# Opening and closing of the trunk kernel rescheduled: bf16-packed pooling bands, a fixed load order at the start, a new mixer step order, and last-layer sums kept in PSUM

A Trainium2 kernel in Tile, reviewed for correctness before it was run.

## The reference

~~~python
import jax, jax.numpy as jnp
from jax import lax
import numpy as np
D_MODEL = 1024
BATCH = 1
SEQ = 512
DEPTH = 2
N_A = DEPTH // 2
N_B = DEPTH - N_A
POOL_WINDOWS = (2, 4, 8, 16)
POOL_GROUPS = len(POOL_WINDOWS)
GC = D_MODEL // POOL_GROUPS
N_HEADS = 16
HEAD_DIM = D_MODEL // N_HEADS
D_FF = 4 * D_MODEL
Q_BLOCK = 128
EPS = 1e-6
kernel_name = "yoco_pool_stickbreak_trunk"
def rms_norm(x, g):
    xf = x.astype(jnp.float32)
    y = xf * lax.rsqrt(jnp.mean(xf * xf, axis=-1, keepdims=True) + EPS)
    return (y * g.astype(jnp.float32)).astype(x.dtype)
def pool_mixer(h, w_grp, scale):
    B, S, D = h.shape
    hf = h.astype(jnp.float32)
    cp = jnp.concatenate([jnp.zeros((B, 1, D), jnp.float32), lax.cumsum(hf, axis=1)], axis=1)
    pos = jnp.arange(S, dtype=jnp.int32)
    outs = []
    for g, w in enumerate(POOL_WINDOWS):
        sl = slice(g * GC, (g + 1) * GC)
        upper = cp[:, 1:, sl]
        lower = jnp.concatenate([jnp.zeros((B, w - 1, GC), jnp.float32), cp[:, :S + 1 - w, sl]], axis=1)
        count = jnp.minimum(pos + 1, w).astype(jnp.float32)[None, :, None]
        outs.append((upper - lower) / count - hf[:, :, sl])
    y = jnp.stack(outs, axis=2)
    y = jnp.einsum('bsgc,gcd->bsgd', y, w_grp.astype(jnp.float32)).reshape(B, S, D)
    return (y * scale.astype(jnp.float32)).astype(h.dtype)
def stick_breaking_attention(q, k, v):
    S = q.shape[2]
    inv_sqrt_d = 1.0 / float(np.sqrt(HEAD_DIM))
    outs = []
    for i in range(S // Q_BLOCK):
        kv_len = (i + 1) * Q_BLOCK
        q_blk = q[:, :, i * Q_BLOCK:kv_len]
        k_blk = k[:, :, :kv_len]
        v_blk = v[:, :, :kv_len]
        z = jnp.einsum('bhqd,bhkd->bhqk', q_blk, k_blk,
                       preferred_element_type=jnp.float32) * inv_sqrt_d
        t_idx = i * Q_BLOCK + jnp.arange(Q_BLOCK, dtype=jnp.int32)[:, None]
        s_idx = jnp.arange(kv_len, dtype=jnp.int32)[None, :]
        mask = s_idx < t_idx
        log1m = jnp.where(mask, -jax.nn.softplus(z), 0.0)
        excl = lax.cumsum(log1m, axis=3, reverse=True) - log1m
        a = jnp.where(mask, jnp.exp(jax.nn.log_sigmoid(z) + excl), 0.0)
        outs.append(jnp.einsum('bhqk,bhkd->bhqd', a, v_blk.astype(jnp.float32)))
    return jnp.concatenate(outs, axis=2).astype(q.dtype)
def sq_relu_mlp(h, w_up, w_down):
    u = jnp.matmul(h, w_up)
    return jnp.matmul(jnp.square(jax.nn.relu(u)), w_down)
def setup_inputs(seed: int = 0) -> dict:
    key = jax.random.key(seed)
    ks = jax.random.split(key, 16)
    D, HD = D_MODEL, N_HEADS * HEAD_DIM
    nrm = lambda k, shape, fan_in: jax.random.normal(k, shape, jnp.float32) * (fan_in ** -0.5)
    gain = lambda k, shape: 1.0 + 0.05 * jax.random.normal(k, shape, jnp.float32)
    return {
        "x": jax.random.normal(ks[0], (BATCH, SEQ, D), jnp.float32),
        "pool_w": nrm(ks[1], (N_A, POOL_GROUPS, GC, GC), GC),
        "pool_scale": 0.5 + jax.random.uniform(ks[2], (N_A, D), jnp.float32),
        "w_q": nrm(ks[3], (N_B, D, HD), D),
        "w_kv": nrm(ks[4], (D, 2 * HD), D),
        "kv_norm_g": gain(ks[5], (D,)),
        "w_o": nrm(ks[6], (N_B, HD, D), HD),
        "w_up": nrm(ks[7], (DEPTH, D, D_FF), D),
        "w_down": nrm(ks[8], (DEPTH, D_FF, D), D_FF),
        "mix_pre_g": gain(ks[9], (DEPTH, D)),
        "mix_post_g": gain(ks[10], (DEPTH, D)),
        "mlp_pre_g": gain(ks[11], (DEPTH, D)),
        "mlp_post_g": gain(ks[12], (DEPTH, D)),
    }
def reference(x, pool_w, pool_scale, w_q, w_kv, kv_norm_g, w_o, w_up, w_down,
              mix_pre_g, mix_post_g, mlp_pre_g, mlp_post_g):
    B, S, D = x.shape
    HD = N_HEADS * HEAD_DIM
    k = v = None
    for layer in range(DEPTH):
        h = rms_norm(x, mix_pre_g[layer])
        if layer < N_A:
            m = pool_mixer(h, pool_w[layer], pool_scale[layer])
        else:
            j = layer - N_A
            q = jnp.matmul(h, w_q[j]).reshape(B, S, N_HEADS, HEAD_DIM).transpose(0, 2, 1, 3)
            o = stick_breaking_attention(q, k, v)
            m = jnp.matmul(o.transpose(0, 2, 1, 3).reshape(B, S, HD), w_o[j])
        x = x + rms_norm(m, mix_post_g[layer])
        h = rms_norm(x, mlp_pre_g[layer])
        x = x + rms_norm(sq_relu_mlp(h, w_up[layer], w_down[layer]), mlp_post_g[layer])
        if layer == N_A - 1:
            kv = jnp.matmul(rms_norm(x, kv_norm_g), w_kv).reshape(B, S, 2, N_HEADS, HEAD_DIM)
            k = kv[:, :, 0].transpose(0, 2, 1, 3)
            v = kv[:, :, 1].transpose(0, 2, 1, 3)
    return x
_drawn_inputs = setup_inputs
def setup_inputs(seed=0):
    import zlib
    import numpy as np
    out = dict(_drawn_inputs(seed))
    spreads = {}
    factors = {}
    for name, (base, spread) in spreads.items():
        noise = np.random.default_rng([zlib.crc32(name.encode()), seed]).standard_normal(out[name].shape)
        drawn = base * np.exp(spread * noise) if base else spread * noise
        out[name] = __import__('jax').numpy.asarray(drawn.astype(out[name].dtype))
    for name, factor in factors.items():
        out[name] = (out[name] * factor).astype(out[name].dtype)
    return out
~~~

## The kernel before

This version passed the check below.

Parts that the change does not touch are left out, as marked.

~~~python
from contextlib import ExitStack, nullcontext
from functools import partial
import numpy as np
import concourse.bass as bass
import concourse.tile as tile
from concourse import mybir
from concourse._compat import with_exitstack
F32 = mybir.dt.float32
F32R = mybir.dt.float32r
ACT = mybir.ActivationFunctionType
ALU = mybir.AluOpType
P = 128
D = 1024
S = 512
T = S // P
KC = D // P
FF = 4096
NJ = FF // P
GRP = 4
GROUPS = (2, 3, 3, 3, 3)
MOST = max(GROUPS)
HEADS = 16
HD = 64
PAIRS = HEADS // 2
WINDOWS = (2, 4, 8, 16)
EPS = 1e-6
TINY = 1e-24
TS = [slice(t * P, (t + 1) * P) for t in range(T)]
NS = [slice(0, 512), slice(512, 1024)]
SEG = {3: (0, 512), 2: (512, 384), 1: (896, 256), 0: (1152, 128)}
NSEG = 1280
MIX_ORDER = [
    (w[0], [int(w[1:])] if w[0] == "z" else [int(c) for c in w[1:]])
    for w in """z11 q00 r1 q01 v0 r0 q1 b0 v1 p00 b1 p01 p02 e0 e1 c01 c00 w0 w1 c02 p10 c10 q2 p12 q3 p11 m00 v2 s00 b2 c11 f10
    m01 v3 p21 p20 c12 s01 b3 c21 V0 p22 f11 c20 m10 g01 g00 m11 p32 c22 a00 i0 i2 a01 s10 f20 s11 k0 p31 S00 k2
    S01 p30 c30 g11 g10 V1 W0 a11 f21 a10 c32 n01 S11 m20 c31 n00 S10 f31 s20 m21 s21 W1 g20 g21 f30 V2 t01 n10
    t00 n11 h00 h01 m31 l01 a20 t10 s31 l00 h10 t11 m30 l10 h11 S20 i1 l11 g30 s30 a21 S21 V3 k1 W2 g31 a30 u0
    a31 i3 u1 n21 n20 S30 S31 W3 t21 n31 t20 u2 n30 t30 h20 k3 h21 t31 l21 h30 l20 l30 h31 l31 u3""".split()
]
ATT_ORDER = [
    (w[0], int(w[1]), [int(c) for c in w[2:]])
    for w in """H001 N2 H101 N3 H023 H123 P0 K12 S0 P1 T0 K23 S1 J2 A0 Q2 T1 K33 S2 J3 A1 Q3 V20 T2 V21 S3 A2 P4 V22 T3
    V23 S4 A3 P5 V30 T4 V31 S5 A4 V323 P6 O001 T5 O023 S6 A5 P7 T6 E1""".split()
]
SPLIT_ORDER = """v00 v01 k0 q0 k1 q1 v02 v03 k2 q2 k3 q3 k4 q4 v20 v21 k5 q5 k6 q6 v30 v31 k7 q7
    o2 o3 o4 o5 o6 o7""".split()
END_ORDER = [
    (w if w.startswith("d7") else w.rstrip("0123456789"), [int(c) for c in w if c.isdigit() and not w.startswith("d7")])
    for w in """D6 R0 R1 z1 z0 x01 z2 x00 x02 y02 sc0 A60 y01 y00 x11 oc60 A61 y11 x10 od60 E01 y10
    mu0 oc61 x12 E00 y12 od61 sc1 T00 hh6 T02 T01 ah00 O00 ah02 d7h ah01 O01 hl6 al02 F01 mu1 E11 ov01
    T11 al00 T10 ah11 al01 F11 ah10 al11 T12 A70 al10 ah12 d7l al12 ov00 A71 oc70 od70 O10 oc71 od71 F00
    ov10 hh7 O11 hl7 G01 ov11 G00 ev01 G11 ev00 s01 E10 ev11 s00 g01 s11 F10 V0 g00 G10 a01 O20 a00 S01
    ev10 S00 O21 ov20 s10 W0 g11 O30 V1 ov21 n01 g10 n00 t01 a11 t00 h01 O31 ov30 a10 S11 E20 ov31 i1
    l01 F20 S10 k1 G20 i0 W1 E21 ev20 R3 n11 k0 s20 F21 t11 h00 g20 G21 R2 E31 h11 l00 ev21 F31 n10 l11
    s21 t10 G31 h10 g21 V2 E30 ev31 a20 s31 F30 l10 S20 G30 a21 i2 u0 ev30 S21 s30 wt2 W2 H g31 g30 vt3 n20 V3 H
    u1 n21 a31 i3 a30 k2 S31 t20 S30 t21 wt3 W3 H h20 u2 l20 n31 k3 n30 h21 t31 t30 h31 l21 u3 h30 l31 l30""".split()
]
def last_steps(text):
    return [(w[0], [int(c) for c in w[1:]]) for w in text.split()]
MLP_ORDER = [
    last_steps("""p00012 p01012 p003 v00 s00 p013 v01 s01 g00 g01 V0 p100123 v10 s10 a00 S00 a01 S01 g10 W0
    p110123 v11 s11 g11 V1 n00 n01 p200123 v20 s20 a10 S10 a11 S11 g20 W1 p210123 v21 s21 g21 V2 n10 n11
    t00 t01 h00 h01 p300123 v30 s30 a20 a21 B t10 h10 S20 t11 h11 S21 W2 l00 l01 p310123 v31 s31 V3
    l10 l11 g30 g31 n20 n21 a30 S30 a31 S31 W3 n30 n31"""),
    last_steps("""p00012 p01012 p003 v00 s00 p013 v01 s01 g00 g01 V0 p100123 v10 s10 a00 a01 g10
    p110123 v11 s11 g11 V1 p200123 v20 s20 a10 a11 g20 p210123 v21 s21 g21 V2 p300123 v30 s30 g30
    p310123 v31 s31 a20 p320123 v32 s32 V3 a21 g31 g32 a30 a31 a32"""),
]
R_SCALE, R_MIX_POST0, R_MLP_PRE0, R_MLP_POST0, R_MIX_POST1, R_MLP_POST1 = range(6)
C_MIX_PRE0, C_KV, C_MIX_PRE1, C_MLP_PRE1 = range(4)
@with_exitstack
def trunk(ctx, tc, x, consts, grow, pw, wup, wdn, wq, wk, wv, wo, out):
    nc = tc.nc
    pool = lambda name, bufs=1, **kw: ctx.enter_context(tc.tile_pool(name=name, bufs=bufs, **kw))
# ... lines 75 to 84 left out
    def ps():
        return psum.tile([P, 512], F32, tag="ps", name=name("ps"))
    xt = [keep.tile([P, D], F32, tag=f"x{t}", name=f"x{t}") for t in range(T)]
    eye = keep.tile([P, P + 4 * KC], F32, tag="eye", name="eye")
    ident, gc = eye[:, :P], eye[:, P:]
    for n in NS:
        nc.sync.dma_start(xt[0][:, n], x[TS[0], n])
    mhalf = keep.tile([P, 1], F32, tag="mhalf", name="mhalf")
    nc.vector.memset(mhalf, -0.5)
    xn3 = work.tile([P, 3, D], F32, tag="xn3", name="xn3")
    turn = [0]
    def xn_tile():
        turn[0] += 1
        return xn3[:, turn[0] % 3]
    def spare_tile():
        return work.tile([P, D], F32, tag="spare", name=name("spare"))
    def gain_row(r, t=None):
        t = work.tile([P, D], F32, tag="grow", name=name("grow")) if t is None else t
        nc.sync.dma_start(t, grow[r : r + 1, :].broadcast_to((P, D)))
        return t
    behind, latest = {}, {}
    def weight(src, tiles, scaled=None, raw=None):
        if raw is None:
            raw = wts.tile([P, D], F32, tag="raw", bufs=2, name=name("raw"))
        nc.sync.dma_start(raw, src)
        def later(engine):
            return tc.issue_after(behind[engine].ins) if engine in behind else nullcontext()
        if scaled is not None:
            with later("pool"):
                scaled(raw)
        hi, lo = tiles
        with later("act"):
            nc.scalar.copy(hi, raw)
        with later("dve"):
            nc.vector.tensor_tensor(out=lo, in0=raw, in1=hi.bitcast(F32), op=ALU.subtract)
        return hi, lo
    def gains(lo, n):
        def scaled(raw):
            m = max(n, 4)
            for k in range(m):
                c, at = raw[:, k * D // m : (k + 1) * D // m], lo + k * n // m
                nc.scalar.mul(c, c, gc[:, at : at + 1])
        return scaled
    gate, queue, made, ahead, dn_pool, att_pool, dn_raw = [False], [], {}, 4, [None], [None], {}
    def want(key, src, scaled=None):
        queue.append((key, src, scaled))
    def place(k):
        if k[0] == "dn":
            return dn_pool[0].pop(0)
        if k == ("o", 6):
            both = att_pool[0].tile([P, 2, D], F32R, tag="v", bufs=2, name=name("w"))
        else:
            count[0] += 1
            fourth = k[0] in "vkqo" and count[0] % 4 == 0 or k[0] == "up" and k[2] == 1
            both = wts.tile([P, 2, D], F32R, tag="wx" if fourth else "w", bufs=1 if fourth else 3, name=name("w"))
        return [both[:, 0], both[:, 1]]
    apart, kept, going = [], {}, []
    def split_apart(mp):
        if going and going[0] is not None and going[0][1] == 3:
            k, _, raw, hi, _ = going.pop(0)
            kept[k] = dram.tile([2, P, D], F32, tag=f"kept{len(kept)}", name=name("kept"))
            for n, t in enumerate((hi.bitcast(F32), raw)):
                latest["sp"] = nc.sync.dma_start(kept[k][n], t)
        if apart:
            k, src, scaled = apart.pop(0)
            n = len(apart) % 5
            if n < 3:
                raw = mp.tile([P, D], F32, tag="apart", bufs=3, name=name("apart"))
            else:
                raw = spare_tile() if n == 3 else work.tile([P, D], F32, tag="grow", name=name("apart"))
# ... lines 155 to 186 left out
    for l in range(2):
# ... lines 188 to 213 left out
        for j in range(NJ - GRP, NJ):
            want(("dn", l, j), wdn[l, j])
    def split(src, hi, lo):
        latest["act"] = nc.scalar.copy(hi, src)
        latest["dve"] = nc.vector.tensor_tensor(out=lo, in0=src, in1=hi.bitcast(F32), op=ALU.subtract)
    def square_sum(src, junk, st, col):
        latest["act"] = nc.scalar.activation(junk, src, ACT.Square, scale=D**-0.5, accum_out=st[:, col : col + 1])
    def total(st, col, eps, op=ALU.add, engine=None):
        (engine or nc.gpsimd).tensor_scalar(
            out=st[:, col + 2 : col + 3], in0=st[:, col : col + 1], scalar1=st[:, col + 1 : col + 2],
            scalar2=eps, op0=ALU.add, op1=op,
        )
    def power(st, col):
        r = st[:, col + 3 : col + 4]
        latest["pool"] = nc.gpsimd.tensor_tensor(out=r, in0=st[:, col + 2 : col + 3], in1=mhalf, op=ALU.pow)
        return r
    def mm3(dst, ah, al, bh, bl, start, stop):
        nc.tensor.matmul(dst, ah, bh, start=start, stop=False)
        nc.tensor.matmul(dst, ah, bl, start=False, stop=False)
        nc.tensor.matmul(dst, al, bh, start=False, stop=stop)
    xnh = keep.tile([P, KC, S], F32R, tag="xnh", name="xnh")
    xnl = keep.tile([P, KC, S], F32R, tag="xnl", name="xnl")
    mlp_eps, normed_by, early = {}, {}, []
    class Update:
        def __init__(self, t, gpost, scaled, eps=EPS, gpre=None, final=False, xn=None, gcol=None):
            self.t, self.gpost, self.scaled, self.eps = t, gpost, scaled, eps
            self.gpre, self.gcol, self.final = gpre, gcol, final
            self.xn = xn_tile() if xn is None else xn
            self.st = keep.tile([P, 8], F32, tag=f"stat{t}", bufs=4, name=name("stat"))
            self.summed = False
            self.cuts = NS
            if final and t == T - 1:
                self.cuts, self.scaled = [NS[0], slice(512, 768), slice(768, 1024)], xn_tile()
        def squares_of(self, n, y):
            square_sum(y, self.xn[:, self.cuts[n]], self.st, (0, 1, 4)[n])
            if n == 1 and len(self.cuts) > 2:
                total(self.st, 0, self.eps)
        def product(self, n, y):
            cut = self.cuts[n]
            return nc.vector.tensor_tensor(out=self.scaled[:, cut], in0=y, in1=self.gpost[:, cut], op=ALU.mult)
        def first_total(self, engine=None):
            total(self.st, 0, self.eps, engine=engine)
            self.summed = True
        def first_rstd(self):
            if len(self.cuts) == 2:
                if not self.summed:
                    self.first_total()
            else:
                both = self.st[:, 2:3]
                nc.gpsimd.tensor_tensor(out=both, in0=both, in1=self.st[:, 4:5], op=ALU.add)
            self.summed = False
            self.r = power(self.st, 0)
        def add_part(self, n):
            x, cut = xt[self.t], self.cuts[n]
            latest["dve"] = nc.vector.scalar_tensor_tensor(
                out=x[:, cut], in0=self.scaled[:, cut], scalar=self.r, in1=x[:, cut], op0=ALU.mult, op1=ALU.add
            )
        def squares_of_x(self, n):
            cut = self.cuts[n]
            square_sum(xt[self.t][:, cut], self.xn[:, cut], self.st, 4 + n)
        def second_total(self, engine=None):
            if self.gpre is None and self.gcol is None:
                total(self.st, 4, EPS, engine=engine)
            else:
                total(self.st, 4, TINY, ALU.max, engine=engine)
            self.summed = True
        def rstd(self):
            normed_by[self.t] = self
            if not self.summed:
                self.second_total()
            self.r = power(self.st, 4)
        def homogeneous_eps(self):
            m, q, r = self.st[:, 6:7], self.st[:, 0:1], self.r
            e = mlp_eps[self.t] = keep.tile([P, 1], F32, tag=f"eps{self.t}", bufs=2, name=name("eps"))
            nc.vector.tensor_scalar(out=q, in0=m, scalar1=EPS, scalar2=r, op0=ALU.add, op1=ALU.mult)
            nc.vector.tensor_scalar(out=q, in0=q, scalar1=r, scalar2=None, op0=ALU.mult)
            nc.vector.scalar_tensor_tensor(out=e, in0=q, scalar=EPS, in1=q, op0=ALU.mult, op1=ALU.mult)
        def norm_part(self, n):
            src, dst = xt[self.t][:, n], self.xn[:, n]
            if self.gpre is None:
                latest["act"] = nc.scalar.mul(dst, src, self.r)
            else:
                latest["dve"] = nc.vector.scalar_tensor_tensor(
                    out=dst, in0=src, scalar=self.r, in1=self.gpre[:, n], op0=ALU.mult, op1=ALU.mult
                )
        def transposes(self, h):
# ... lines 300 to 315 left out
        def low(self, h, pt):
# ... lines 317 to 320 left out
            for c in range(4):
                k = self.gcol + 4 * h + c
                latest["dve"] = nc.vector.scalar_tensor_tensor(
                    out=lo[:, c], in0=v[:, c], scalar=gc[:, k : k + 1], in1=hi[:, c].bitcast(F32),
                    op0=ALU.mult, op1=ALU.subtract,
                )
        def transpose(self):
# ... lines 328 to 332 left out
    def need(*tiles):
        for t in tiles:
            if t in pending:
                pending.pop(t).transpose()
    def contract(lhs, w, y, first, tiles):
        last = len(lhs) - 1
        for t in tiles:
            for n in NS:
                pd = ps()
                for c, ((lh, ll), (wh, wl)) in enumerate(zip(lhs, w)):
                    mm3(pd, lh[:, TS[t]], ll[:, TS[t]], wh[:, n], wl[:, n], c == 0, c == last)
                part = y[t][:, n]
                if first:
                    nc.scalar.copy(part, pd)
                else:
                    nc.vector.tensor_tensor(out=part, in0=pd, in1=part, op=ALU.add)
            fill()
    def finish(l, lhs, w, y, update):
        ups = [update(t, y[t]) for t in range(T)]
        bank = {}
        def product(t, n, *cs):
            cut = ups[t].cuts[n]
            if (t, n) not in bank:
                bank[t, n] = ps()[:, : cut.stop - cut.start]
            for c in cs:
                (lh, ll), (wh, wl) = lhs[c], w[c]
                mm3(
                    bank[t, n], lh[:, TS[t]], ll[:, TS[t]], wh[:, cut], wl[:, cut], c == 0, c == len(lhs) - 1
                )
        def evacuate(t, n):
            part = y[t][:, ups[t].cuts[n]]
            nc.vector.tensor_tensor(out=part, in0=bank.pop((t, n)), in1=part, op=ALU.add)
        def add(t, n):
            ups[t].add_part(n)
            if l == 1:
                cut = ups[t].cuts[n]
                nc.sync.dma_start(out[TS[t], cut], xt[t][:, cut])
        def transposes(t, h):
            bank["t", t, h] = ups[t].transposes(h)
        steps = {
            "p": product, "v": evacuate, "a": add, "t": transposes, "B": lambda: behind.update(latest),
            "s": lambda t, n: ups[t].squares_of(n, y[t][:, ups[t].cuts[n]]),
            "g": lambda t, n: ups[t].product(n, y[t][:, ups[t].cuts[n]]),
            "V": lambda t: ups[t].first_rstd(), "S": lambda t, n: ups[t].squares_of_x(n),
            "W": lambda t: ups[t].rstd(), "n": lambda t, n: ups[t].norm_part(NS[n]),
            "h": lambda t, h: ups[t].high(h, bank["t", t, h]), "l": lambda t, h: ups[t].low(h, bank["t", t, h]),
        }
        on = mybir.EngineType
        with tc.manual_schedule(engines={on.PE, on.Activation, on.DVE, on.Pool}):
            for step, which in MLP_ORDER[l]:
                steps[step](*which)
# ... lines 384 to 386 left out
    def y_tiles():
        return [work.tile([P, D], F32, tag=f"y{t}", name=name(f"y{t}")) for t in range(T)]
    class Seven:
        PRODUCTS = (
            (0, "r11", "w11", 0, 0), (1, "s3", "t3", 1, 1), (0, "s2", "t2", 1, 0), (1, "r22", "t4", 1, 0),
            (0, "s1", "t1", 1, 1), (2, "r12", "w21", 0, 0), (0, "s4", "w22", 0, 1),
        )
        def __init__(self, l, first, n, mp):
            self.l, self.first, self.n, self.mp = l, first, n, mp
            self.banks, self.written, self.operands = {}, None, {}
        def load(self, second):
# ... lines 398 to 400 left out
            else:
                w = self.w1 = self.mp.tile([P, MOST, D], F32, tag="w1", name=name("w1"))
            src = wdn[self.l, self.first : self.first + 2 * n].rearrange("(n k) p d -> k p n d", k=2)
            nc.sync.dma_start(w[:, :n], src[1 if second else 0])
        def squares(self):
            self.r = self.mp.tile([P, 2, MOST, S], F32, tag="r", bufs=2, name=name("r"))
        def part(self, b):
            return self.r[:, b % 2, b // 2]
        def left(self, i):
# ... lines 410 to 412 left out
            if i == 0:
                self.s1 = self.mp.tile([P, MOST, S // 2], F32, tag="s1", name=name("s1"))
# ... lines 415 to 423 left out
            a = self.mp.tile([P, 2, MOST, S // 2], F32R, tag="a", bufs=2, name=name("a"))
            split(src, a[:, 0, :n], a[:, 1, :n])
            return a
        def right(self, i):
            n, key = self.n, self.PRODUCTS[i][2]
            w11, w12, w21, w22 = (w[:, :n, h] for w in (self.w1, self.w2) for h in NS)
            if i == 0:
                self.e = self.mp.tile([P, MOST, 512], F32, tag="e", name=name("e"))
# ... lines 432 to 442 left out
            w = self.mp.tile([P, 2, MOST, 512], F32R, tag="w", bufs=2, name=name("w"))
            split(src, w[:, 0, :n], w[:, 1, :n])
            return w
        def make(self, i):
            self.operands[i] = self.left(i), self.right(i)
        def product(self, i, y, first):
            a, w = self.operands.pop(i)
            at, _, _, tokens, half = self.PRODUCTS[i]
# ... lines 451 to 466 left out
    def mlp(l, mp, update):
# ... lines 468 to 475 left out
        def up(j, pu=None):
# ... lines 477 to 482 left out
            else:
                r = mp.tile([P, S], F32, tag="rp", name=name("rp"))
            nc.scalar.activation(r, pu, ACT.Relu)
            nc.scalar.activation(r, r, ACT.Square)
            if j >= plain:
                if j < plain + 3:
                    if j == plain:
                        squares.append(mp.tile([P, 3, 2, S], F32R, tag="r", bufs=2, name=name("sq")))
                    a = squares[0][:, j - plain]
                else:
                    a = work.tile([P, 2, S], F32R, tag="spare", name=name("sq"))
# ... lines 494 to 498 left out
        if l == 0:
            apart_hi[0] = wts.tile([P, 2, D], F32R, tag="wx", name=name("wx"))
# ... lines 501 to 519 left out
        for g, group in enumerate(groups):
# ... lines 521 to 531 left out
            for i in range(7):
# ... lines 533 to 546 left out
                elif i == 5:
                    piece = lambda tag, k, bufs=1: mp.tile([P, k, D], F32R, tag=tag, bufs=bufs, name=name("dn"))
                    w, e, x = piece("w1", 3), piece("e", 1), piece("w", 3, 2)
                    c, d = (piece("apart", 1, 3)[:, 0] for _ in range(2))
                    dn_raw["dn", l, NJ - 2] = mp.tile([P, D], F32, tag="apart", bufs=3, name=name("dn"))
                    dn_pool[0] = [[w[:, 0], w[:, 1]], [w[:, 2], e[:, 0]], [c, d], [x[:, 0], x[:, 1]]]
                if l == 0:
                    behind.update(latest)
                fill(1 + (coming is None and i == 6))
        assert not apart and not going
        gpost = gain_row((R_MLP_POST0, R_MLP_POST1)[l])
        count[0] = 0
        w = [get(("dn", l, j)) for j in range(plain, NJ)]
        dn_pool[0] = None
        fill(ahead)
        finish(l, squares[1:], w, y, lambda t, y: update(t, y, gpost))
    def up_block(pu, w, cols, last=False, ks=range(KC)):
        wh = w[0].rearrange("p (k c) -> p k c", k=KC)
        wl = w[1].rearrange("p (k c) -> p k c", k=KC)
        def low(k):
            nc.tensor.matmul(pu[:, cols], wl[:, k, :], xnh[:, k, cols], start=False, stop=k == KC - 1)
        for k in ks:
            nc.tensor.matmul(pu[:, cols], wh[:, k, :], xnh[:, k, cols], start=k == 0, stop=False)
            nc.tensor.matmul(pu[:, cols], wh[:, k, :], xnl[:, k, cols], start=False, stop=False)
            if not last:
                low(k)
        if last:
            for k in range(KC):
                low(k)
    with tc.tile_pool(name="mix0", bufs=1, reuse_waits="tile") as mp:
        warm = mp.tile([P, 512], mybir.dt.bfloat16, tag="warm", name="warm")
        nc.gpsimd.memset(warm, 0.0)
        BW = P + max(WINDOWS)
        bands = [mp.tile([P, 4 * BW], F32, tag=f"band{i}", name=f"band{i}") for i in range(2)]
        row = mp.tile([P, D], F32, tag="row", name="row")
        nc.vector.memset(row, 0.0)
        ones = mp.tile([P, P], F32, tag="ones", name="ones")
        nc.gpsimd.memset(ones, 1.0)
        nc.sync.dma_start(row[:1], grow[R_SCALE : R_SCALE + 1, :])
        at = P + 4 * KC
        nc.sync.dma_start(bands[0], consts[:, at : at + 4 * BW])
        nc.sync.dma_start(xt[1], x[TS[1], :])
        nc.sync.dma_start(eye, consts[:, :at])
        wpool = [mp.tile([P, D], F32, tag=f"pw{i}", name=f"pw{i}") for i in range(2)]
        nc.sync.dma_start(wpool[0], pw[0])
        nc.sync.dma_start(bands[1], consts[:, at + 4 * BW :])
        nc.sync.dma_start(wpool[1], pw[1])
        nc.sync.dma_start(xt[2], x[TS[2], :])
        nc.sync.dma_start(xt[3], x[TS[3], :])
        gpost = gain_row(R_MIX_POST0)
        gpre0 = gain_row(R_MLP_PRE0, spare_tile())
        scale = mp.tile([P, D], F32, tag="scale", name="scale")
        junk = mp.tile([P, D], F32, tag="junk", name="junk")
        pwarm = ps()
        left, stats, ups, ys, own = {}, {}, {}, {}, {}
        BLOCKS = [range(0, 3), range(3, 6), range(6, 8)]
        def busy(n):
            for _ in range(n):
                nc.tensor.matmul(pwarm, warm[:, :P], warm, start=True, stop=True)
        def scale_row(n):
            left["r", n] = ps()
            nc.tensor.matmul(left["r", n], ones, row[:, NS[n]], start=True, stop=True)
        def scale_copy(n):
            nc.scalar.copy(scale[:, NS[n]], left.pop(("r", n)))
        def linear(i):
            for b in range(4):
                k, g = C_MIX_PRE0 * KC + 4 * i + b, 2 * i + b // 2
                w = wpool[i][:, b * 256 : (b + 1) * 256]
                nc.vector.scalar_tensor_tensor(
                    out=w, in0=w, scalar=gc[:, k : k + 1], in1=scale[:, g * 256 : (g + 1) * 256],
                    op0=ALU.mult, op1=ALU.mult,
                )
        def first_squares(t, n=None):
            if t not in stats:
                stats[t] = keep.tile([P, 8], F32, tag=f"stat{t}", bufs=4, name=name("stat"))
            if n is None:
                nc.vector.memset(stats[t][:, 1:2], 0.0)
                square_sum(xt[t], junk, stats[t], 0)
            else:
                square_sum(xt[t][:, NS[n]], junk[:, NS[n]], stats[t], n)
        def first_norm(t):
            total(stats[t], 0, EPS)
            left["v", t] = power(stats[t], 0)
        def band(t):
            own[t] = mp.tile([P, 4 * BW], F32, tag=f"own{t}", name=f"own{t}")
            nc.vector.tensor_scalar(
                out=own[t], in0=bands[min(t, 1)], scalar1=left.pop(("v", t)), scalar2=None, op0=ALU.mult
            )
        def pooled(t, i):
            left["p", t, i] = ps()
            for c, cb in enumerate(BLOCKS[i]):
                g = cb // 2
                nc.tensor.matmul(
                    left["p", t, i][:, c * BW : (c + 1) * BW], xt[t][:, cb * P : (cb + 1) * P],
                    own[t][:, g * BW : (g + 1) * BW], start=True, stop=True,
                )
        def copied(t, i):
            if t not in ys:
                ys[t] = mp.tile([P, KC, BW], F32, tag=f"y{t}", name=f"y{t}")
            b = BLOCKS[i]
            n = len(b) * BW
            nc.scalar.copy(
                ys[t][:, b[0] : b[-1] + 1].rearrange("p k c -> p (k c)"), left.pop(("p", t, i))[:, :n]
            )
        def reached(t, h):
            b = slice(4 * h, 4 * h + 4)
            first = ys[t][:, b, : max(WINDOWS)]
            nc.vector.tensor_tensor(out=first, in0=first, in1=ys[t - 1][:, b, P:], op=ALU.add)
        def mixed(t, h):
            if t not in ups:
                xn = mp.tile([P, D], F32, tag="xn", name="xn") if t == T - 1 else None
                ups[t] = Update(t, gpost, mp.tile([P, D], F32, tag=f"m{t}", name=f"m{t}"), gpre=gpre0, xn=xn)
            pm = left["m", t, h] = ps()
            for g in (2 * h, 2 * h + 1):
                o = pm[:, (g % 2) * 256 : (g % 2) * 256 + 256]
                for k in range(2):
                    ws = slice(((g % 2) * 2 + k) * 256, ((g % 2) * 2 + k) * 256 + 256)
                    nc.tensor.matmul(o, ys[t][:, 2 * g + k, :P], wpool[h][:, ws], start=k == 0, stop=k == 1)
        def transposes(t, h):
            left["t", t, h] = ups[t].transposes(h)
        def load_up(j):
            k, src, _ = queue.pop(0)
            assert k == ("up", 0, j)
            if j < 2:
                raw = wts.tile([P, D], F32, tag="raw", bufs=2, name=name("raw"))
            else:
                raw = mp.tile([P, D], F32, tag=f"raw{j}", name=name("raw"))
            nc.sync.dma_start(raw, src)
            left["L", j] = raw, place(k)
        def high_up(j):
            raw, (hi, lo) = left["L", j]
            latest["act"] = nc.scalar.copy(hi, raw)
        def low_up(j):
            raw, (hi, lo) = left["L", j]
            latest["dve"] = nc.vector.tensor_tensor(out=lo, in0=raw, in1=hi.bitcast(F32), op=ALU.subtract)
        def half_up(j):
            early.append((ps(), left.pop(("L", j))[1]))
            up_block(*early[j], slice(0, S // 2))
        steps = {
            "z": busy, "r": scale_row, "e": scale_copy, "w": linear, "q": first_squares, "v": first_norm,
            "b": band, "p": pooled, "c": copied, "f": reached, "m": mixed,
            "s": lambda t, h: ups[t].squares_of(h, left["m", t, h]),
            "g": lambda t, h: ups[t].product(h, left["m", t, h]),
            "X": lambda t: (ups[t].first_total(nc.vector), ups[t].first_rstd()),
            "Y": lambda t: (ups[t].second_total(nc.vector), ups[t].rstd()),
            "V": lambda t: ups[t].first_rstd(), "a": lambda t, h: ups[t].add_part(h),
            "S": lambda t, h: ups[t].squares_of_x(h), "W": lambda t: ups[t].rstd(),
            "n": lambda t, h: ups[t].norm_part(NS[h]), "t": transposes,
            "h": lambda t, h: ups[t].high(h, left["t", t, h]), "l": lambda t, h: ups[t].low(h, left["t", t, h]),
            "i": high_up, "k": low_up, "u": half_up,
        }
        for j in range(GRP):
            load_up(j)
        on = mybir.EngineType
        with tc.manual_schedule(engines={on.PE, on.Activation, on.DVE, on.Pool}):
            for step, which in MIX_ORDER:
                steps[step](*which)
    with tc.tile_pool(name="mlp0", bufs=1, reuse_waits="tile") as mp:
        mlp(0, mp, lambda t, y, gpost: Update(t, gpost, y, mlp_eps[t]))
    with tc.tile_pool(name="att", bufs=1, reuse_waits="tile") as ap:
        att_pool[0] = ap
        def value_tile(u):
            return ap.tile([P, T, 4, 2, HD], F32R, tag="v", bufs=2, name=name("v"))
# ... lines 710 to 715 left out
        half_w, half_bank = [], {}
        def half_values(i, part):
            if not half_w:
                half_w.extend(get(("v", 0, h)) for h in range(4))
                for u in range(2):
                    vs[u] = None, value_tile(u)
            for s in part:
                if i == 0:
                    half_bank[s] = ps()
# ... lines 725 to 732 left out
            if i == 1 and T - 1 in part:
                fill(ahead)
        def values(u, part):
            if u not in vs:
                vs[u] = [get(("v", u, h)) for h in range(2)], value_tile(u)
# ... lines 738 to 759 left out
        def qk_tile(tag):
            return ap.tile([P, S], F32R, tag=tag, name=name(tag))
# ... lines 762 to 770 left out
        begin = ap.tile([P, NSEG], mybir.dt.bfloat16, tag="begin", name="begin")
        us = [ap.tile([P, NSEG + 1], F32, tag=f"u{a}", name=f"u{a}") for a in range(2)]
# ... lines 773 to 784 left out
        class Head:
            SCORES = (((3,), 0), ((2,), 512), ((1, 0), 896))
            TURNS = ((0,), (1, 3), (2,))
# ... lines 788 to 799 left out
            def for_(self, b):
                if b not in self.to:
                    if not self.to:
                        self.w = ap.tile([P, NSEG], F32, tag="w", bufs=2, name=name("w"))
# ... lines 804 to 807 left out
            def scan(self):
                self.e = ap.tile([P, NSEG], F32, tag="e", name=name("e"))
# ... lines 810 to 815 left out
            def turn(self, b):
# ... lines 817 to 819 left out
                hi, lo = (
                    ap.tile([P, n], F32R, tag=f"{x}{n}", bufs=4 if n == S else 2, name=name(x)) for x in ("ah", "al")
# ... lines 822 to 883 left out
        def pair_tile(p):
            if p < PAIRS - 1:
                both = ap.tile([P, D], F32R, tag="ohl", bufs=5, name=name("ohl"))
            else:
                both = ap.tile([P, NSEG], F32R, tag="e", name=name("ohl"))[:, :D]
            return both[:, NS[0]], both[:, NS[1]]
        def o_tile():
            return ap.tile([P, S], F32, tag="o", name=name("o"))
# ... lines 892 to 904 left out
        def end():
# ... lines 906 to 911 left out
            def released(i):
                if held:
                    info = mybir.DependencyInfo(mybir.DependencyClass.Sync, mybir.DependencyReason.DATA)
                    tc.add_manual_dep(i.ins, held.pop().name, info, reason="port")
            def projected(key, t, n, pairs, first, stop):
                if first:
                    bank[key, t, n] = ps()
# ... lines 919 to 949 left out
            def load_out(c, parts):
# ... lines 951 to 953 left out
                for n in parts:
                    if c == 7:
                        w[c][n] = ap.tile([P, NSEG], F32R, tag="w", bufs=2, name=name("w"))[:, :D]
                    nc.sync.dma_start(w[c][n].bitcast(F32), kept["o", c][n])
            def load_up(j):
                src = taken("up", 1, j)[1]
                up[j] = wts.tile([P, D], F32, tag="raw", bufs=2, name=name("raw"))
# ... lines 961 to 1000 left out
        qk, heads, gpost1 = {}, {}, None
        def step(what, i, part):
            nonlocal gpost1
            if what == "H":
# ... lines 1005 to 1015 left out
            elif what == "S":
                gate[0] = True
                heads[i] = weights(i)
                fill()
            elif what == "T":
                transposed([heads[i][a] for a in part or range(2)])
                behind.update(latest)
            elif what == "A":
                mix_pair(i, vs[i // 2][1])
            elif what == "O" and part:
                out_proj(i, part)
                if gpost1 is None:
                    with tc.issue_after(latest["sp"].ins):
                        gpost1 = gain_row(R_MIX_POST1)
        with tc.manual_schedule(engines={mybir.EngineType.PE}):
            for x in ATT_ORDER[:-1]:
                step(*x)
        end()
    with tc.tile_pool(name="mlp1", bufs=1, reuse_waits="tile") as mp:
        mlp(1, mp, lambda t, y, gpost: Update(t, gpost, y, mlp_eps[t], final=True))
def constants(gains):
    s, t = np.arange(P)[:, None], np.arange(P)[None, :]
    eye = (s == t).astype(np.float32)
    first, later = [], []
    for w in WINDOWS:
        inside = ((s <= t) & (s > t - w)).astype(np.float32)
        before = ((s - P > t - w).astype(np.float32) / np.float32(w))[:, : max(WINDOWS)]
        first.extend((inside / np.minimum(t + 1, w).astype(np.float32) - eye, before))
        later.extend((inside / np.float32(w) - eye, before))
    return np.concatenate([eye, gains, *first, *later], axis=1).astype(np.float32)
def kernel(x, pool_w, pool_scale, w_q, w_kv, kv_norm_g, w_o, w_up, w_down,
           mix_pre_g, mix_post_g, mlp_pre_g, mlp_post_g):
    import concourse.bacc as bacc
    from concourse.bass_utils import run_bass_kernel_spmd
    a = {k: np.asarray(v) for k, v in locals().items() if not k.startswith(("bacc", "run"))}
    col = lambda g: g.reshape(KC, P).T
    blocks = lambda w, n: w.reshape(KC, P, -1, n).transpose(2, 1, 0, 3)
    wv = np.concatenate([
        blocks(w, n).reshape(-1, P, c, D).transpose(0, 2, 1, 3).reshape(4, P, D)
        for w, n, c in ((a["w_kv"][:, D : D + 512], 512, 4), (a["w_kv"][:, D + 512 :], 256, 2))
    ])
    arrays = {
        "x": a["x"][0],
        "consts": constants(
            np.concatenate([col(a["mix_pre_g"][0]), col(a["kv_norm_g"]), col(a["mix_pre_g"][1]),
             col(a["mlp_pre_g"][1])], 1)
        ),
        "grow": np.stack([
            a["pool_scale"][0], a["mix_post_g"][0], a["mlp_pre_g"][0], a["mlp_post_g"][0],
            a["mix_post_g"][1], a["mlp_post_g"][1],
        ]),
        "pw": a["pool_w"][0].reshape(2, 4, P, 256).transpose(0, 2, 1, 3).reshape(2, P, D),
        "wup": np.stack([blocks(w, P).reshape(NJ, P, D) for w in a["w_up"]]),
        "wdn": a["w_down"].reshape(2, NJ, P, D),
        "wq": blocks(a["w_q"][0], P).reshape(PAIRS, P, D),
# ... lines 1071 to 1076 left out
    for key, v in arrays.items():
        v = np.ascontiguousarray(v)
        given[f"in_{key}"] = v
        args.append(nc.dram_tensor(f"in_{key}", v.shape, mybir.dt.from_np(v.dtype), kind="ExternalInput").ap())
    args.append(nc.dram_tensor("out_0", (S, D), F32, kind="ExternalOutput").ap())
# ... lines 1082 to 1086 left out
~~~

## The change

The change shortens the two ends of the kernel. At the start it packs the pooling bands as exact bf16 pairs with a small fp32 patch for the first 16 positions, fixes the order of the SP loads, and follows a new hand-written step order. At the end, the last two token tiles of the final MLP keep their sums in PSUM through the square, the gain product and the residual add. The final quarter-row's add is split between ScalarE and GpSimd, and two output stores become one.

~~~diff
--- before.py
+++ after.py
@@ -30,13 +30,13 @@
 SEG = {3: (0, 512), 2: (512, 384), 1: (896, 256), 0: (1152, 128)}
 NSEG = 1280
 MIX_ORDER = [
     (w[0], [int(w[1:])] if w[0] == "z" else [int(c) for c in w[1:]])
-    for w in """z11 q00 r1 q01 v0 r0 q1 b0 v1 p00 b1 p01 p02 e0 e1 c01 c00 w0 w1 c02 p10 c10 q2 p12 q3 p11 m00 v2 s00 b2 c11 f10
-    m01 v3 p21 p20 c12 s01 b3 c21 V0 p22 f11 c20 m10 g01 g00 m11 p32 c22 a00 i0 i2 a01 s10 f20 s11 k0 p31 S00 k2
-    S01 p30 c30 g11 g10 V1 W0 a11 f21 a10 c32 n01 S11 m20 c31 n00 S10 f31 s20 m21 s21 W1 g20 g21 f30 V2 t01 n10
-    t00 n11 h00 h01 m31 l01 a20 t10 s31 l00 h10 t11 m30 l10 h11 S20 i1 l11 g30 s30 a21 S21 V3 k1 W2 g31 a30 u0
-    a31 i3 u1 n21 n20 S30 S31 W3 t21 n31 t20 u2 n30 t30 h20 k3 h21 t31 l21 h30 l20 l30 h31 l31 u3""".split()
+    for w in """z8 q00 q01 r1 v0 e1 q1 r0 b0 v1 p00 p01 b1 p02 p11 e0 c00 p10 w0 p12 q2 w1 c01 c11 c10 m00 c02 q3 v2 v3 f10 s00
+    m01 b2 c12 p22 f11 g00 s01 m10 m11 c22 g01 b3 i0 V0 s10 p21 a00 a01 S00 S01 p32 W0 s11 p20 k0 g10 p30 c21
+    c32 i1 p31 V1 g11 c30 n00 n01 t01 c31 f21 t00 c20 a10 a11 f20 m21 S10 S11 k1 W1 g21 f30 f31 n11 m20 g20 n10
+    h01 s21 m30 t10 i2 h00 s20 l01 t11 h10 l00 X2 l10 a20 h11 a21 s30 m31 l11 s31 u0 S21 u1 S20 g30 g31 V3 W2
+    a30 a31 i3 n20 n21 S30 t21 S31 W3 h21 k2 t20 k3 u2 h20 n30 t30 n31 l21 h30 l20 t31 h31 l30 u3 l31""".split()
 ]
 ATT_ORDER = [
     (w[0], int(w[1]), [int(c) for c in w[2:]])
     for w in """H001 N2 H101 N3 H023 H123 P0 K12 S0 P1 T0 K23 S1 J2 A0 Q2 T1 K33 S2 J3 A1 Q3 V20 T2 V21 S3 A2 P4 V22 T3
@@ -62,10 +62,10 @@
     p110123 v11 s11 g11 V1 n00 n01 p200123 v20 s20 a10 S10 a11 S11 g20 W1 p210123 v21 s21 g21 V2 n10 n11
     t00 t01 h00 h01 p300123 v30 s30 a20 a21 B t10 h10 S20 t11 h11 S21 W2 l00 l01 p310123 v31 s31 V3
     l10 l11 g30 g31 n20 n21 a30 S30 a31 S31 W3 n30 n31"""),
     last_steps("""p00012 p01012 p003 v00 s00 p013 v01 s01 g00 g01 V0 p100123 v10 s10 a00 a01 g10
-    p110123 v11 s11 g11 V1 p200123 v20 s20 a10 a11 g20 p210123 v21 s21 g21 V2 p300123 v30 s30 g30
-    p310123 v31 s31 a20 p320123 v32 s32 V3 a21 g31 g32 a30 a31 a32"""),
+    p110123 v11 s11 g11 V1 p200123 v20 s20 a10 a11 g20 p210123 v21 s21 V2 g21 a20 p300123 v30 s30 a21 p310123
+    v31 s31 g30 p320123 v32 s32 g31 V3 g32 a30 a31 A32"""),
 ]
 R_SCALE, R_MIX_POST0, R_MLP_PRE0, R_MLP_POST0, R_MIX_POST1, R_MLP_POST1 = range(6)
 C_MIX_PRE0, C_KV, C_MIX_PRE1, C_MLP_PRE1 = range(4)
 @with_exitstack
@@ -97,11 +97,12 @@
         turn[0] += 1
         return xn3[:, turn[0] % 3]
     def spare_tile():
         return work.tile([P, D], F32, tag="spare", name=name("spare"))
+    rows = []
     def gain_row(r, t=None):
         t = work.tile([P, D], F32, tag="grow", name=name("grow")) if t is None else t
-        nc.sync.dma_start(t, grow[r : r + 1, :].broadcast_to((P, D)))
+        rows.append(nc.sync.dma_start(t, grow[r : r + 1, :].broadcast_to((P, D))))
         return t
     behind, latest = {}, {}
     def weight(src, tiles, scaled=None, raw=None):
         if raw is None:
@@ -239,19 +240,22 @@
             self.t, self.gpost, self.scaled, self.eps = t, gpost, scaled, eps
             self.gpre, self.gcol, self.final = gpre, gcol, final
             self.xn = xn_tile() if xn is None else xn
             self.st = keep.tile([P, 8], F32, tag=f"stat{t}", bufs=4, name=name("stat"))
-            self.summed = False
+            self.summed, self.held = False, {}
             self.cuts = NS
             if final and t == T - 1:
                 self.cuts, self.scaled = [NS[0], slice(512, 768), slice(768, 1024)], xn_tile()
         def squares_of(self, n, y):
             square_sum(y, self.xn[:, self.cuts[n]], self.st, (0, 1, 4)[n])
             if n == 1 and len(self.cuts) > 2:
                 total(self.st, 0, self.eps)
-        def product(self, n, y):
+        def product(self, n, y, within=False):
             cut = self.cuts[n]
-            return nc.vector.tensor_tensor(out=self.scaled[:, cut], in0=y, in1=self.gpost[:, cut], op=ALU.mult)
+            if within:
+                self.held[n] = y
+            out = y if within else self.scaled[:, cut]
+            return nc.vector.tensor_tensor(out=out, in0=y, in1=self.gpost[:, cut], op=ALU.mult)
         def first_total(self, engine=None):
             total(self.st, 0, self.eps, engine=engine)
             self.summed = True
         def first_rstd(self):
@@ -259,16 +263,22 @@
                 if not self.summed:
                     self.first_total()
             else:
                 both = self.st[:, 2:3]
-                nc.gpsimd.tensor_tensor(out=both, in0=both, in1=self.st[:, 4:5], op=ALU.add)
+                nc.vector.tensor_tensor(out=both, in0=both, in1=self.st[:, 4:5], op=ALU.add)
             self.summed = False
             self.r = power(self.st, 0)
         def add_part(self, n):
             x, cut = xt[self.t], self.cuts[n]
+            src = self.held.pop(n) if n in self.held else self.scaled[:, cut]
             latest["dve"] = nc.vector.scalar_tensor_tensor(
-                out=x[:, cut], in0=self.scaled[:, cut], scalar=self.r, in1=x[:, cut], op0=ALU.mult, op1=ALU.add
+                out=x[:, cut], in0=src, scalar=self.r, in1=x[:, cut], op0=ALU.mult, op1=ALU.add
             )
+        def add_apart(self, n):
+            x, cut = xt[self.t], self.cuts[n]
+            part = self.scaled[:, cut]
+            nc.scalar.mul(part, self.held.pop(n), self.r)
+            nc.gpsimd.tensor_tensor(out=x[:, cut], in0=part, in1=x[:, cut], op=ALU.add)
         def squares_of_x(self, n):
             cut = self.cuts[n]
             square_sum(xt[self.t][:, cut], self.xn[:, cut], self.st, 4 + n)
         def second_total(self, engine=None):
@@ -348,9 +358,11 @@
                     nc.vector.tensor_tensor(out=part, in0=pd, in1=part, op=ALU.add)
             fill()
     def finish(l, lhs, w, y, update):
         ups = [update(t, y[t]) for t in range(T)]
-        bank = {}
+        bank, sums = {}, {}
+        def within(t):
+            return l == 1 and t >= T - 2
         def product(t, n, *cs):
             cut = ups[t].cuts[n]
             if (t, n) not in bank:
                 bank[t, n] = ps()[:, : cut.stop - cut.start]
@@ -360,20 +372,22 @@
                     bank[t, n], lh[:, TS[t]], ll[:, TS[t]], wh[:, cut], wl[:, cut], c == 0, c == len(lhs) - 1
                 )
         def evacuate(t, n):
             part = y[t][:, ups[t].cuts[n]]
-            nc.vector.tensor_tensor(out=part, in0=bank.pop((t, n)), in1=part, op=ALU.add)
-        def add(t, n):
-            ups[t].add_part(n)
-            if l == 1:
-                cut = ups[t].cuts[n]
+            src = bank.pop((t, n))
+            total = sums[t, n] = src if within(t) else part
+            nc.vector.tensor_tensor(out=total, in0=src, in1=part, op=ALU.add)
+        def add(t, n, apart=False):
+            (ups[t].add_apart if apart else ups[t].add_part)(n)
+            if l == 1 and (t, n) != (T - 1, 1):
+                cut = NS[1] if t == T - 1 and n == 2 else ups[t].cuts[n]
                 nc.sync.dma_start(out[TS[t], cut], xt[t][:, cut])
         def transposes(t, h):
             bank["t", t, h] = ups[t].transposes(h)
         steps = {
             "p": product, "v": evacuate, "a": add, "t": transposes, "B": lambda: behind.update(latest),
-            "s": lambda t, n: ups[t].squares_of(n, y[t][:, ups[t].cuts[n]]),
-            "g": lambda t, n: ups[t].product(n, y[t][:, ups[t].cuts[n]]),
+            "s": lambda t, n: ups[t].squares_of(n, sums[t, n]), "A": lambda t, n: add(t, n, True),
+            "g": lambda t, n: ups[t].product(n, sums[t, n], within(t)),
             "V": lambda t: ups[t].first_rstd(), "S": lambda t, n: ups[t].squares_of_x(n),
             "W": lambda t: ups[t].rstd(), "n": lambda t, n: ups[t].norm_part(NS[n]),
             "h": lambda t, h: ups[t].high(h, bank["t", t, h]), "l": lambda t, h: ups[t].low(h, bank["t", t, h]),
         }
@@ -576,26 +590,30 @@
     with tc.tile_pool(name="mix0", bufs=1, reuse_waits="tile") as mp:
         warm = mp.tile([P, 512], mybir.dt.bfloat16, tag="warm", name="warm")
         nc.gpsimd.memset(warm, 0.0)
         BW = P + max(WINDOWS)
-        bands = [mp.tile([P, 4 * BW], F32, tag=f"band{i}", name=f"band{i}") for i in range(2)]
+        NW, REACH = len(WINDOWS), max(WINDOWS)
+        half = NW * BW // 2
+        packed = mp.tile([P, half + NW * REACH], F32, tag="band", name="band")
+        later = packed[:, :half].bitcast(mybir.dt.bfloat16).rearrange("p (w c) -> p w c", w=NW)
+        first = packed[:, half:].rearrange("p (w c) -> p w c", w=NW)
         row = mp.tile([P, D], F32, tag="row", name="row")
         nc.vector.memset(row, 0.0)
         ones = mp.tile([P, P], F32, tag="ones", name="ones")
         nc.gpsimd.memset(ones, 1.0)
-        nc.sync.dma_start(row[:1], grow[R_SCALE : R_SCALE + 1, :])
         at = P + 4 * KC
-        nc.sync.dma_start(bands[0], consts[:, at : at + 4 * BW])
-        nc.sync.dma_start(xt[1], x[TS[1], :])
-        nc.sync.dma_start(eye, consts[:, :at])
         wpool = [mp.tile([P, D], F32, tag=f"pw{i}", name=f"pw{i}") for i in range(2)]
-        nc.sync.dma_start(wpool[0], pw[0])
-        nc.sync.dma_start(bands[1], consts[:, at + 4 * BW :])
-        nc.sync.dma_start(wpool[1], pw[1])
-        nc.sync.dma_start(xt[2], x[TS[2], :])
-        nc.sync.dma_start(xt[3], x[TS[3], :])
-        gpost = gain_row(R_MIX_POST0)
-        gpre0 = gain_row(R_MLP_PRE0, spare_tile())
+        with tc.manual_schedule(engines={mybir.EngineType.SP}):
+            nc.sync.dma_start(row[:1], grow[R_SCALE : R_SCALE + 1, :])
+            nc.sync.dma_start(packed, consts[:, at:])
+            nc.sync.dma_start(xt[1], x[TS[1], :])
+            nc.sync.dma_start(eye, consts[:, :at])
+            nc.sync.dma_start(wpool[0], pw[0])
+            nc.sync.dma_start(xt[2], x[TS[2], :])
+            nc.sync.dma_start(wpool[1], pw[1])
+            nc.sync.dma_start(xt[3], x[TS[3], :])
+            gpost = gain_row(R_MIX_POST0)
+            gpre0 = gain_row(R_MLP_PRE0, spare_tile())
         scale = mp.tile([P, D], F32, tag="scale", name="scale")
         junk = mp.tile([P, D], F32, tag="junk", name="junk")
         pwarm = ps()
         left, stats, ups, ys, own = {}, {}, {}, {}, {}
@@ -626,20 +644,20 @@
                 square_sum(xt[t][:, NS[n]], junk[:, NS[n]], stats[t], n)
         def first_norm(t):
             total(stats[t], 0, EPS)
             left["v", t] = power(stats[t], 0)
-        def band(t):
-            own[t] = mp.tile([P, 4 * BW], F32, tag=f"own{t}", name=f"own{t}")
-            nc.vector.tensor_scalar(
-                out=own[t], in0=bands[min(t, 1)], scalar1=left.pop(("v", t)), scalar2=None, op0=ALU.mult
-            )
+        def own_band(t):
+            own[t] = mp.tile([P, NW, BW], F32, tag=f"own{t}", name=f"own{t}")
+            r = left.pop(("v", t))
+            for dst, src in [(own[t], later)] + ([(own[t][:, :, :REACH], first)] if t == 0 else []):
+                nc.vector.tensor_scalar(out=dst, in0=src, scalar1=r, scalar2=None, op0=ALU.mult)
         def pooled(t, i):
             left["p", t, i] = ps()
             for c, cb in enumerate(BLOCKS[i]):
                 g = cb // 2
                 nc.tensor.matmul(
                     left["p", t, i][:, c * BW : (c + 1) * BW], xt[t][:, cb * P : (cb + 1) * P],
-                    own[t][:, g * BW : (g + 1) * BW], start=True, stop=True,
+                    own[t][:, g], start=True, stop=True,
                 )
         def copied(t, i):
             if t not in ys:
                 ys[t] = mp.tile([P, KC, BW], F32, tag=f"y{t}", name=f"y{t}")
@@ -683,9 +701,9 @@
             early.append((ps(), left.pop(("L", j))[1]))
             up_block(*early[j], slice(0, S // 2))
         steps = {
             "z": busy, "r": scale_row, "e": scale_copy, "w": linear, "q": first_squares, "v": first_norm,
-            "b": band, "p": pooled, "c": copied, "f": reached, "m": mixed,
+            "b": own_band, "p": pooled, "c": copied, "f": reached, "m": mixed,
             "s": lambda t, h: ups[t].squares_of(h, left["m", t, h]),
             "g": lambda t, h: ups[t].product(h, left["m", t, h]),
             "X": lambda t: (ups[t].first_total(nc.vector), ups[t].first_rstd()),
             "Y": lambda t: (ups[t].second_total(nc.vector), ups[t].rstd()),
@@ -694,10 +712,11 @@
             "n": lambda t, h: ups[t].norm_part(NS[h]), "t": transposes,
             "h": lambda t, h: ups[t].high(h, left["t", t, h]), "l": lambda t, h: ups[t].low(h, left["t", t, h]),
             "i": high_up, "k": low_up, "u": half_up,
         }
-        for j in range(GRP):
-            load_up(j)
+        with tc.issue_after(rows[-1].ins):
+            for j in range(GRP):
+                load_up(j)
         on = mybir.EngineType
         with tc.manual_schedule(engines={on.PE, on.Activation, on.DVE, on.Pool}):
             for step, which in MIX_ORDER:
                 steps[step](*which)
@@ -1039,11 +1058,14 @@
     first, later = [], []
     for w in WINDOWS:
         inside = ((s <= t) & (s > t - w)).astype(np.float32)
         before = ((s - P > t - w).astype(np.float32) / np.float32(w))[:, : max(WINDOWS)]
-        first.extend((inside / np.minimum(t + 1, w).astype(np.float32) - eye, before))
+        first.append((inside / np.minimum(t + 1, w).astype(np.float32) - eye)[:, : max(WINDOWS)])
         later.extend((inside / np.float32(w) - eye, before))
-    return np.concatenate([eye, gains, *first, *later], axis=1).astype(np.float32)
+    bits = np.ascontiguousarray(np.concatenate(later, axis=1)).view(np.uint32)
+    assert not (bits & 0xFFFF).any()
+    packed = np.ascontiguousarray((bits >> 16).astype(np.uint16)).view(np.float32)
+    return np.concatenate([eye, gains, packed, *first], axis=1).astype(np.float32)
 def kernel(x, pool_w, pool_scale, w_q, w_kv, kv_norm_g, w_o, w_up, w_down,
            mix_pre_g, mix_post_g, mlp_pre_g, mlp_post_g):
     import concourse.bacc as bacc
     from concourse.bass_utils import run_bass_kernel_spmd
~~~

## The check

The check is the build for the chip, then a run in the instruction-level simulator with its race detector on. The run must end, and the outputs must be finite and agree with the reference within bounds. The ways it can end:

A. it passes
B. a data race: two accesses to the same memory (SBUF, PSUM or DRAM) that nothing orders, a PSUM bank conflict among them
C. a semaphore race: a wait that different increments can meet, or an increment or clear that is not ordered with a wait and can change what the wait sees
D. deadlock or hang: instructions wait on each other for ever, whether the build finds the cycle, the simulator stops, or the run times out
E. NaN or inf turns up in an output or on the way
F. wrong values: finite, but they differ from the reference by more than the check allows
G. a read of memory that was never written or still holds another tile's data, or an access out of bounds
H. the build refuses the kernel: no space, an operand or instruction that the hardware rules do not allow, or a check of the builder such as low-precision accumulation
I. the chip stops the program with an error

## The review, before the run

**PSUM sums held in the last layer.** For tiles 2 and 3, `total = sums[t, n] = src if within(t) else part` adds y into the bank.
- `s` reads the bank on ScalarE, then `g` multiplies it in place on VectorE, then `a` or `A32` reads it.
- Every `s` precedes its `g` in the new list: s20/g20, s21/g21, s30/g30, s31/g31, s32/g32. The squares therefore see the sum before the gain.
- Each VectorE instruction has one PSUM input and an fp32 output, which the Trainium skill's PSUM page allows.
- Nine PSUM tiles are written. p20 and p21 free at a20 and a21, before p31. At p32 only p30, p31 and p32 need be live.
- The tiles are `[P, 512]` fp32, one bank each, so ScalarE on p32 and VectorE on p31 do not share a bank.

**Statistics for tile 3.** `s31` issues the GpSimd `total` into column 2. V3 then adds column 4 on VectorE after s32, and `power` follows on GpSimd. Every edge goes through `st`, which Tile tracks, and none points backwards in program order.

**`add_apart`.** `nc.scalar.mul(part, self.held.pop(n), self.r)` moves the data to SBUF, so the GpSimd add never touches PSUM. `part` lies in the xn slot that tile 1 used for junk, and that overlap is inside one tracked tile.

**Stores.** (3,1) issues none. (3,2) stores columns 512 to 1023 and depends on both the VectorE and the GpSimd writes to `xt[3]`. Nothing is missed or stored twice.

**Mixer order, data.** The step set is the same as before, except that X2 replaces V2.
- Each `f` follows the copies it reads: f10 after c00, c01, c10, c11; f21 after c11, c12, c21, c22; f30 after c20, c21, c30, c31.
- Each `m` follows its `f` and `w`. w0 follows e0, and w1 follows e1.
- All pooling reads of `xt[t]` precede the `a` steps that overwrite it.
- `self.r` is a Python attribute that W replaces. Both `a` steps come before W for every tile.
- u0 reads columns 0 to 255 of `xnh` and `xnl`. All eight h and l steps of tiles 0 and 1 precede it.
- `early` is filled in order u0 to u3.

**Mixer order, banks.** Walking the list, live banks peak at 6, at t30: u0, u1, u2, t21, t20, t30. Even with strict rotation over eight slots, each reused tile has its last reader earlier in the list. Every dependency points backwards, so in-order engines cannot form a cycle.

**Packed bands.** BW is 144, so four windows give 576 bf16 values, or 288 words; the patch adds 64. `consts[:, at:]` is 512 − 160 = 352 columns, the width of `packed`.
- The largest-precision entries, 7/8 and 15/16, are exact in bf16, and the assertion checks it.
- Little-endian pairing keeps element order. Some words look like fp32 subnormals, but they are only copied; none is a NaN pattern.
- For t ≥ 16, min(t+1, w) = w, so patching 16 columns of `own[0]` is enough. The patch follows the full write on the same tile.
- VectorE computes in fp32, as the Trainium skill's VectorE page says, so the bf16 input loses nothing.

**Load order.** The first SP transfer in the block waits only for the memset of `row`. The other destinations are first uses of their slots. `issue_after(rows[-1].ins)` points at an earlier SP instruction. The DMA handle has `.ins`, as `latest["sp"].ins` already relied on.

**Names.** `total` inside `evacuate` is local. The new `first`, `later` and `half` do not capture any visible closure's variables.

**Least trusted place.** `packed[:, :half].bitcast(mybir.dt.bfloat16)` changes element size on a sliced tile; every other visible bitcast keeps four bytes. A builder refusal there, or of a manual schedule on SP, is the main remaining way to fail. The slice is contiguous along its last dimension, so a rescaled last dimension is well defined.

Chances: A 88%, B 2%, C 1%, D 2%, E 1%, F 2%, G 1%, H 3%, I 0%.

Forecast: A

## The result

The version passed the check. It also gave the right result on a Trainium2 chip.

## Which parts matter

Each of these was run through the same check:

- the change without its part at lines 34 to 67 (from `for w in """z11 q00 r1 q01 v0 r0 q1 b0 v1 p00 b1 p01 p02 e0 e1 c01 c00`) of the kernel before: passed the check

## Why

**Sums kept in PSUM.** In `evacuate`, `total = sums[t, n] = src if within(t) else part` leaves the sum for tiles 2 and 3 of the last layer in its bank. `product` then overwrites that bank with `out = y if within else self.scaled[:, cut]`. The squares must be taken before this. The new list has s20 before g20, s21 before g21, s30 before g30, s31 before g31 and s32 before g32. Tile's tracking of the bank turns that code order into a wait of VectorE on ScalarE.

In the mixer, g21 comes before s21 and g20 before s20. That is harmless, because `within` is false there and the gain product goes to SBUF. The same order in the last layer would have squared the sum times the gain, giving finite wrong values (not run).

**Bank lifetimes.** a20 stands before p30 and a21 before p31. At p32 only p30, p31 and p32 need to be live. In the mixer list the peak is six live tiles, at t30: u0, u1, u2, t21, t20 and t30. Taking eight slots, as the review does, each tile that must give up its bank to a later one has its last reader earlier in the list than that later tile's first write, so no in-order engine waits for a bank on its own later step.

**The split add.** `nc.scalar.mul(part, self.held.pop(n), self.r)` moves the last quarter from PSUM to SBUF. Only then does GpSimd add it to `xt`. Giving the held bank directly to GpSimd would break the rule that GpSimd has no access to PSUM.

**The joined store.** The store for (3, 1) is skipped, and (3, 2) stores all of `NS[1]`. This is right because a31 stands before A32: the store is coded after both writers. With A32 first, the store would have been coded before a31 and would have sent out columns 512 to 767 without their update (not run).

**Statistics of tile 3.** s31 issues the GpSimd `total` into column 2. V3 adds column 4 on VectorE after s32, and `power` follows on GpSimd. Moving that add from GpSimd to VectorE changes the engine only; the order still goes through `st`.

**Packed bands.** Four windows of 144 columns give 576 bf16 values, or 288 words, and the patch adds 64. 288 + 64 = 352, the width of `packed`. Entries such as 1/16 and -15/16 are exact in bf16, and `assert not (bits & 0xFFFF).any()` enforces it. The inexact values such as 1/3 occur only where min(t+1, w) < w, that is for t below 15, and the fp32 patch covers 16 columns. A patch of 8 columns would have left window 16 wrong at positions 8 to 14 of the first tile (not run).

**Loads.** In the lines shown, the one earlier write to its destinations that the SP block has to wait for is the memset of `row`; the other destinations are first uses. `rows[-1].ins` is an earlier SP instruction, so the added edge cannot close a cycle.

**What the runs settle.** The whole change passed, and so did the change with the old step lists. The rest of the change therefore does not need the new lists to pass the check. With the old lists `add_apart` is never called, since they contain no `A` step, so it is exercised only by the whole change. The number of PSUM slots, the body of `transposes`, all of `high` and the first lines of `low` are omitted, so their part in the argument is not checked line by line.

## On a chip

The version also gave the right result on a Trainium2 chip. In general a simulator pass does not fix the real timing between engines, and the Trainium skill's PSUM page says that two engines on one bank and quadrant at once raise an error and can corrupt data. Here protection against that rests on the waits Tile derives from code order; how often the chip run was repeated is not shown.

## The review in hindsight

The forecast was right. The deciding step was to pair each `s` with its `g` in the new last-layer list and to see that "The squares therefore see the sum before the gain"; with the in-place product, that order is what keeps the values right. The count of 352 columns and the count of live banks at p32 dealt with two other risks. The run with the old lists, where a20 comes after p31 and a21 after p32, shows that the earlier placing of those adds was not needed to pass.

One statement is inaccurate: "The step set is the same as before, except that X2 replaces V2." The warm-up step also changed, from z11 to z8. Those matmuls only write `pwarm`, which no line shown reads, so the conclusion stands. The review also did not mention that the mixer list puts g21 before s21, which is safe only because the product there goes to SBUF.

The bitcast to bf16 was named as the least trusted place; the build accepted it.

## What to carry to other kernels

When an operation is changed to write in place, list every other reader of that buffer and check in code order that each one that needs the old contents stands before it and each one that needs the new contents stands after it; a schedule that was safe with a separate output may not be safe any more. When a hand-written step list changes, check producers before consumers for each buffer and count live PSUM banks at every allocation. When constants are packed to a narrower type, check that each value is exact, with an assertion where the array is made, and work out which positions need the wide form.
